# A change to a kernel

A Trainium2 kernel in Tile for eight cores. Each change is traced through the code before it is run; then its result is given, and at the end why.

## The inputs

From the reference program:

~~~python
D_MODEL = 1024
BATCH = 1
SEQ = 256
DEPTH = 1
MEM_LEN = 256
NORM_EPS = 1e-6
SSD_HEAD_DIM = 64
SSD_HEADS = D_MODEL // SSD_HEAD_DIM
SSD_INNER = SSD_HEADS * SSD_HEAD_DIM
SSD_GROUPS = 4
SSD_HEADS_PER_GROUP = SSD_HEADS // SSD_GROUPS
SSD_STATE = 128
SSD_CONV = 4
SSD_CHUNK = 128
SSD_CONV_CH = SSD_INNER + 2 * SSD_GROUPS * SSD_STATE
FOX_HEAD_DIM = 128
FOX_HEADS = D_MODEL // FOX_HEAD_DIM
FOX_INNER = FOX_HEADS * FOX_HEAD_DIM
Q_BLOCK = 128
N_BRANCH = 2
IN_SPLITS = (SSD_INNER, SSD_CONV_CH, SSD_HEADS, FOX_INNER, FOX_INNER, FOX_INNER, FOX_HEADS, N_BRANCH * D_MODEL)
IN_COLS = sum(IN_SPLITS)
X_HEADS = 4
X_HEAD_DIM = D_MODEL // X_HEADS
N_EXPERTS = 32
TOP_K = 4
D_EXPERT = D_MODEL
SWIGLU_ALPHA = 1.702
SWIGLU_LIMIT = 7.0
EXPERT_BLOCK = 128
kernel_name = 'hybrid_ssd_fox_moe_layer'
~~~

The reference program's inputs, by name, type and shape, before any split over the cores:

~~~text
x: bfloat16 [1, 256, 1024]
mem: bfloat16 [1, 256, 1024]
norm_mix_g: bfloat16 [1, 1024]
w_in: bfloat16 [1, 1024, 8216]
conv_w: bfloat16 [1, 4, 2048]
conv_b: bfloat16 [1, 2048]
dt_bias: bfloat16 [1, 16]
a_log: bfloat16 [1, 16]
d_skip: bfloat16 [1, 16]
ssd_norm_g: bfloat16 [1, 1024]
w_ssd_branch: bfloat16 [1, 1024, 1024]
b_forget: bfloat16 [1, 8]
w_fox_branch: bfloat16 [1, 1024, 1024]
b_gates: bfloat16 [1, 2, 1024]
w_out: bfloat16 [1, 1024, 1024]
norm_cross_g: bfloat16 [1, 1024]
norm_mem_g: bfloat16 [1, 1024]
w_cross_q: bfloat16 [1, 1024, 1024]
w_cross_kv: bfloat16 [1, 1024, 2048]
w_cross_o: bfloat16 [1, 1024, 1024]
norm_ffn_g: bfloat16 [1, 1024]
w_router: bfloat16 [1, 1024, 32]
b_router: bfloat16 [1, 32]
w_expert_in: bfloat16 [1, 32, 1024, 2048]
b_expert_in: bfloat16 [1, 32, 2048]
w_expert_out: bfloat16 [1, 32, 1024, 1024]
b_expert_out: bfloat16 [1, 32, 1024]
norm_final_g: bfloat16 [1024]
~~~

## The kernel

This version passes the check below. Parts that the changes do not touch are left out, as marked.

~~~python
import contextlib
from concourse import mybir
import concourse.bass as bass
from concourse.alu_op_type import AluOpType as A
AF = mybir.ActivationFunctionType
BF = mybir.dt.bfloat16
F16 = mybir.dt.float16
F32 = mybir.dt.float32
CORES = ("core_a", "core_b", "hbm")
G8 = [list(range(8))]
NEG = -1.0e30
EPS = 1e-6
def input_shard_spec():
    return {
        "w_ssd_branch": (None, None, CORES),
        "w_fox_branch": (None, None, CORES),
        "w_out": (None, None, CORES),
        "w_cross_q": (None, None, ("core_a", "core_b")),
        "w_cross_o": (None, None, CORES),
        "w_expert_in": (None, CORES, None, None),
        "b_expert_in": (None, CORES, None),
        "w_expert_out": (None, CORES, None, None),
# ... lines 23 to 30 left out
def kernel(tc, ins, outs):
    nc = tc.nc
    pe, act, dve, pool, sp = nc.tensor, nc.scalar, nc.vector, nc.gpsimd, nc.sync
# ... lines 34 to 36 left out
    uid = [0]
    def nm(p):
        uid[0] += 1
        return f"{p}{uid[0]}"
    bulk = []
    DEPTH = 4
    def after(a, b):
        tc.add_manual_dep(a.ins, b.ins.name, mybir.DependencyInfo(mybir.DependencyClass.Sync, mybir.DependencyReason.DATA), reason="bound the bulk loads in flight")
    def bulk_load(dst, src):
        d = sp.dma_start(out=dst, in_=src)
        if len(bulk) >= DEPTH:
            after(d, bulk[-DEPTH])
        bulk.append(d)
    RING = 14
    stack = contextlib.ExitStack()
    def gather_all(i, dst, src, pattern, sizes=None):
        inc = cc.remote_dma_broadcast_einops(dst, src, remote_sem=cc.sems[i], repeat=pattern, sizes=sizes)
        cc.wait_inc(cc.sems[i], inc, acquire=[dst])
    with (
        tc.sbuf_pool(name="cst", bufs=1) as cst,
# ... lines 57 to 60 left out
    ):
        def bank(cols, dt=F32):
            return pp.tile([128, cols], dt, tag="b", name=nm("ps"))
        TAGS = {
            "x_sb": "S1", "yall": "S1", "ow0": "S1",
            "oall": "S5", "ow1": "S5", "h1a": "S4", "oxg": "S4",
            "oP": "R1", "oPG": "R2", "oPT": "D1",
            "fall": "S2", "rec": "S2",
            "mall": "S3", "fo": "S3",
            "uT": "S7", "xgT": "S7",
            "mem_sb": "S8", "wqT": "S8", "un": "S8",
            "mT": "S9", "part": "S9",
            "mqk": "S10", "sq2": "S10",
            "usq0": "R1", "msq0": "R1", "sgf": "R1",
            "usq1": "R2", "msq1": "R2", "sqf": "R2",
# ... lines 76 to 89 left out
        def T(shape, dt, name):
            return sb.tile(shape, dt, name=name, tag=TAGS.get(name, name))
        def ring(shape):
            return wex.tile(shape, BF, tag="w", name=nm("w"), bufs=RING)
        x_sb = T([128, 2, 1024], BF, "x_sb")
        xv = ins["x"][0].rearrange("(t p) d -> p t d", p=128)
        sp.dma_start(out=x_sb[:, 0], in_=xv[:, 0])
# ... lines 97 to 99 left out
        w_in = ins["w_in"][0]
        def wseg(dst, col):
            bulk_load(dst, w_in[:, col].rearrange("(k p) c -> p k c", p=128))
        grp = spid // 2
# ... lines 104 to 126 left out
        w_gt, w_fs = rC[:, 0:2], rC[:, 2:4]
# ... lines 128 to 131 left out
        w_kv = ring([128, 8, 512])
# ... lines 133 to 139 left out
        w_out = rE[:, 2048:3072].rearrange("p (k c) -> p k c", k=8)
        w_o = rE[:, 3072:4096].rearrange("p (k c) -> p k c", k=8)
        bulk_load(w_out, ins["w_out"][0].rearrange("(p k) c -> p k c", p=128))
        xc = T([128, 2, 128], BF, "xc")
        sp.dma_start(out=xc[:], in_=ins["x"][0][:, bass.ds(spid * 128, 128)].rearrange("(t p) d -> p t d", p=128))
# ... lines 145 to 147 left out
        b1t = T([16, 4, 128], BF, "b1t")
        sp.dma_start(out=b1t[:], in_=ins["b_expert_in"][0].rearrange("e (c p) -> c e p", p=128))
        b2t = T([4, 1024], BF, "b2t")
        sp.dma_start(out=b2t[:], in_=ins["b_expert_out"][0])
        gfin = T([32, 1024], BF, "gfin")
        sp.dma_start(out=gfin[:], in_=ins["norm_final_g"][None, :].to_broadcast([32, 1024]))
        def const(shape, dt, name):
            return cst.tile(shape, dt, name=name)
        id16 = const([128, 128], F16, "id16")
        pool.memset(id16[:], 0.0)
        pool.affine_select(out=id16[:], in_=id16[:], compare_op=A.not_equal, fill=1.0, base=0, pattern=[[-1, 128]], channel_multiplier=1)
        mhalf = const([128, 2], F32, "mhalf")
# ... lines 160 to 166 left out
        gcol = T([128, 32], F32, "gcol")
        pg8 = bank(8, BF)
        pe.transpose(pg8[:], g8[:], idb[0:8, 0:8])
        dve.tensor_copy(gcol[:, 0:8], pg8[:])
        def norm_transpose(src, gc, name):
            ss = T([128, 2], F32, name + "ss")
            dgx = T([128, 2, 128], F16, name + "dgx")
            dstT = T([128, 8, 256], F16, name + "T")
            sq0 = T([128, 1024], BF, name + "sq0")
            sq1 = T([128, 1024], BF, name + "sq1")
            act.activation(sq0[:], src[:, 0], AF.Square, accum_out=ss[:, 0:1])
            dve.scalar_tensor_tensor(out=sq1[:], in0=src[:, 1], scalar=1.0, in1=src[:, 1], op0=A.mult, op1=A.mult, accum_out=ss[:, 1:2])
            dve.tensor_scalar(out=ss[:], in0=ss[:], scalar1=1.0 / 1024, scalar2=EPS, op0=A.mult, op1=A.add)
            pool.tensor_tensor(out=ss[:], in0=ss[:], in1=mhalf[:], op=A.pow)
            for t in range(2):
                dve.tensor_scalar(out=dgx[:, t], in0=id16[:], scalar1=ss[:, t : t + 1], scalar2=None, op0=A.mult)
            for h in range(2):
                for t in range(2):
                    pt = bank(512)
                    for k in range(4):
                        kk = h * 4 + k
                        pe.matmul(pt[:, k * 128 : (k + 1) * 128], lhsT=src[:, t, kk * 128 : (kk + 1) * 128], rhs=dgx[:, t], start=(k == 0), stop=(k == 3))
                    if h == 1 and t == 0:
                        for k in range(4):
                            act.activation(dstT[:, 4 + k, 0:128], pt[:, k * 128 : (k + 1) * 128], AF.Copy, scale=gcol[:, gc + 4 + k : gc + 5 + k])
                    else:
                        dve.tensor_tensor(
                            out=dstT[:, h * 4 : h * 4 + 4, t * 128 : (t + 1) * 128],
                            in0=pt[:].rearrange("p (k f) -> p k f", k=4),
                            in1=gcol[:, gc + h * 4 : gc + h * 4 + 4].unsqueeze(2).to_broadcast([128, 4, 128]),
                            op=A.mult,
                        )
            return dstT
# ... lines 200 to 205 left out
        U, ONE = uone[:, 0:128], uone[:, 128:256]
# ... lines 207 to 217 left out
        gssd = T([128, 128], BF, "gssd")
        pool.dma_start(out=gssd[:], in_=ins["ssd_norm_g"][0:1, :].to_broadcast([128, 128]))
        g24 = T([24, 128], BF, "g24")
        for i, n in enumerate(("norm_mem_g", "norm_cross_g", "norm_ffn_g")):
            pool.dma_start(out=g24[i * 8 : i * 8 + 8], in_=ins[n][0].rearrange("(k p) -> k p", p=128))
        b_r = T([128, 32], BF, "b_r")
        pool.dma_start(out=b_r[:], in_=ins["b_router"][0:1, :].to_broadcast([128, 32]))
        iot = const([128, 64], F32, "iot")
        pool.iota(iot[:], pattern=[[1, 64]], base=1, channel_multiplier=0, allow_small_or_imprecise_dtypes=True)
        fold = const([128, 2, 32], F16, "fold")
        pool.memset(fold[:], 0.0)
        f16 = const([128, 16], F32, "f16")
        dve.reduce_sum(out=f16[:], in_=id16[:].rearrange("p (r a) -> p a r", r=8), axis=mybir.AxisListType.X)
        for i in range(2):
            dve.tensor_copy(fold[:, i, 16 * i : 16 * i + 16], f16[:])
        thr = const([128, 3], F32, "thr")
        for i in range(3):
            pool.memset(thr[:, i : i + 1], 64.5 * (i + 1))
        ind = const([16, 4, 2, 2, 64], BF, "ind")
        pool.memset(ind[:], 0.0)
        pool.affine_select(out=ind[:], in_=ind[:], compare_op=A.not_equal, fill=1.0, base=0, pattern=[[-2, 4], [-8, 2], [-1, 2], [0, 64]], channel_multiplier=1)
        sel2 = const([4, 4, 64], BF, "sel2")
        pool.memset(sel2[:], 0.0)
        pool.affine_select(out=sel2[:], in_=sel2[:], compare_op=A.not_equal, fill=1.0, base=0, pattern=[[-1, 4], [0, 64]], channel_multiplier=1)
        id8 = const([128, 128], F16, "id8")
        dve.tensor_scalar(out=id8[:], in0=id16[:], scalar1=0.125, scalar2=None, op0=A.mult)
        id2 = const([128, 128], BF, "id2")
# ... lines 245 to 250 left out
        yall = T([128, 8, 256], F16, "yall")
        fall = T([128, 8, 256], F16, "fall")
        mall = T([128, 8, 256], F16, "mall")
        h1a = T([128, 8, 256], F16, "h1a")
        oall = T([128, 8, 256], F16, "oall")
        h2a = T([128, 8, 256], F16, "h2a")
        cc = stack.enter_context(tc.collective(replica_groups=G8, shared_outs=[ssa[:], yall[:], fall[:], mall[:], h1a[:], oall[:], h2a[:]], sems=7))
# ... lines 258 to 348 left out
        act.copy(xtok[:], xt_ps[:].rearrange("p (t f) -> p t f", t=2))
        def ab(t, i, j):
            return ahl[:, t, i, j : j + 1].to_broadcast([128, 128])
        Gm = T([128, 2, 384], F16, "Gm")
# ... lines 353 to 369 left out
        py = [bank(256), bank(256)]
# ... lines 371 to 389 left out
        tg = T([128, 2, 256], F32, "tg")
# ... lines 391 to 433 left out
        pe.transpose(pg24[:], g24[:], idb[0:24, 0:24])
        dve.tensor_copy(gcol[:, 8:32], pg24[:])
        memT = norm_transpose(mem_sb, 8, "m")
        kT = T([128, 2, 256], F16, "kT")
        vm = T([128, 2, 256], F16, "vm")
        for c in range(2):
            ps = bank(256)
            for k in range(8):
                pe.matmul(ps[:], lhsT=w_kv[:, k, c * 128 : (c + 1) * 128], rhs=memT[:, k], start=(k == 0), stop=(k == 7))
            act.copy(kT[:, c], ps[:])
        pe.transpose(ptT[:, 0:128], pf[:, 0, 0:128], id16[:])
        pe.transpose(ptT[:, 128:256], pf[:, 1, 0:128], id16[:])
        pe.transpose(ptT[:, 256:384], pf[:, 1, 128:256], id16[:])
        dve.tensor_copy(pT[:], ptT[:])
        pe.matmul(po[:], lhsT=v_sb[:, 0], rhs=pT[:, 0:256], start=True, stop=False)
        pe.matmul(po[:, 128:256], lhsT=v_sb[:, 1], rhs=pT[:, 256:384], start=False, stop=True)
        yf = T([128, 256], F16, "yf")
        dve.tensor_copy(yf[:], po[:])
        gather_all(2, fall[:], yf[:], "R (a b) f -> S (R a) b f", {"b": 8})
        for t in range(2):
            ps = bank(256)
            for k in range(8):
                pe.matmul(ps[:], lhsT=memT[:, k, t * 128 : (t + 1) * 128], rhs=w_kv[:, k, 256:512], start=(k == 0), stop=(k == 7))
            act.copy(vm[:, t], ps[:])
        wqT = T([128, 2, 1024], BF, "wqT")
        for c in range(2):
            ps = bank(1024, BF)
            for k in range(8):
                pe.transpose(ps[:, k * 128 : (k + 1) * 128], w_q[:, k, c * 128 : (c + 1) * 128], idb[:])
            (act.copy if c == 0 else dve.tensor_copy)(wqT[:, c], ps[:])
        mqk = T([128, 8, 256], F16, "mqk")
        for k in range(8):
            ps = bank(256)
            for c in range(2):
                pe.matmul(ps[:], lhsT=wqT[:, c, k * 128 : (k + 1) * 128], rhs=kT[:, c], start=(c == 0), stop=(c == 1))
            if k % 2 == 0:
                dve.tensor_scalar(out=mqk[:, k], in0=ps[:], scalar1=gcol[:, 16 + k : 17 + k], scalar2=None, op0=A.mult)
            else:
                act.activation(mqk[:, k], ps[:], AF.Copy, scale=gcol[:, 16 + k : 17 + k])
        wrg = T([128, 8, 32], F16, "wrg")
        for k in range(8):
            dve.tensor_scalar(out=wrg[:, k], in0=w_r[:, k], scalar1=gcol[:, 24 + k : 25 + k], scalar2=None, op0=A.mult)
        mg = T([128, 2, 256], F32, "mg")
        for i, ysrc in enumerate((yall, fall)):
            ps = bank(256)
            for k in range(8):
                pe.matmul(ps[:], lhsT=w_fs[:, i, k], rhs=ysrc[:, k], start=(k == 0), stop=(k == 7))
            dve.scalar_tensor_tensor(out=mg[:, i], in0=tg[:, i], scalar=1.0, in1=ps[:], op0=A.add, op1=A.mult)
        mrg = T([128, 256], F16, "mrg")
        dve.tensor_tensor(out=mrg[:], in0=mg[:, 0], in1=mg[:, 1], op=A.add)
        gather_all(3, mall[:], mrg[:], "R (a b) f -> S (R a) b f", {"b": 8})
        ph = bank(256)
        for t in range(2):
            pe.matmul(ph[:, t * 128 : (t + 1) * 128], lhsT=xc[:, t], rhs=id2[:], start=(t == 0), stop=False)
        for k in range(8):
            pe.matmul(ph[:], lhsT=w_out[:, k], rhs=mall[:, k], start=False, stop=(k == 7))
        h1T = T([128, 256], F32, "h1T")
        h1s = T([128, 256], F16, "h1s")
        act.mul(h1s[:], ph[:], 0.5)
        dve.tensor_scalar(out=h1T[:], in0=ph[:], scalar1=0.5, scalar2=None, op0=A.mult)
        gather_all(4, h1a[:], h1s[:], "R p f -> S p R f")
        half = (pid % 2) * 128
        h1h = T([128, 8, 128], F16, "h1h")
        dve.tensor_copy(h1h[:], h1a[:, :, bass.ds(half, 128)])
        sqh = T([128, 8, 128], BF, "sqh")
        act.activation(sqh[:], h1h[:], AF.Square)
        psq = bank(1)
        for k in range(8):
            pe.matmul(psq[:], lhsT=sqh[:, k], rhs=uone[:, 255:256], start=(k == 0), stop=(k == 7))
        rq = T([128, 1], F32, "rq")
        dve.tensor_scalar(out=rq[:], in0=psq[:], scalar1=1.0 / 1024, scalar2=EPS, op0=A.mult, op1=A.add)
        pool.tensor_tensor(out=rq[:], in0=rq[:], in1=mhalf[:, 0:1], op=A.pow)
        rq2 = T([128, 2], F32, "rq2")
        dve.tensor_scalar(out=rq2[:, 0:1], in0=rq[:], scalar1=1.0 / 16, scalar2=None, op0=A.mult)
        ps = bank(256)
        for k in range(8):
            pe.matmul(ps[:], lhsT=h1h[:, k], rhs=mqk[:, k], start=(k == 0), stop=(k == 7))
        mxc = T([128, 2], F32, "mxc")
        dve.reduce_max(out=mxc[:, 0:1], in_=ps[:], axis=mybir.AxisListType.X)
        dve.tensor_scalar(out=mxc[:, 0:1], in0=mxc[:, 0:1], scalar1=rq2[:, 0:1], scalar2=-1.0, op0=A.mult, op1=A.mult)
        pc_ = T([128, 256], F16, "pc_")
        act.activation(pc_[:], ps[:], AF.Exp, bias=mxc[:, 0:1], scale=rq2[:, 0:1], accum_out=mxc[:, 1:2])
        dve.reciprocal(mxc[:, 1:2], mxc[:, 1:2])
        dve.tensor_scalar(out=pc_[:], in0=pc_[:], scalar1=mxc[:, 1:2], scalar2=None, op0=A.mult)
# ... lines 518 to 539 left out
        w1d = ins["w_expert_in"][0]
        w2d = ins["w_expert_out"][0]
        order = []
# ... lines 543 to 545 left out
        chunks = {}
        def chunk(key):
            if key not in chunks:
                kind, e, j = key
                if kind == 1:
                    w = ring([128, 8, 2, 256])
                    src = w1d[e].rearrange("(k p) (h x c) -> p k h x c", p=128, h=2, x=4)[:, :, :, j]
                    for h in range(2):
                        for k in range(0, 8, 4):
                            bulk_load(w[:, k : k + 4, h], src[:, k : k + 4, h])
                else:
                    w = ring([128, 4, 1024])
                    n = 1 if key == order[-1] else 2
                    for i in range(0, 4, n):
                        bulk_load(w[:, i : i + n], w2d[e, j * 512 + i * 128 : j * 512 + (i + n) * 128].rearrange("(k p) d -> p k d", p=128))
                chunks[key] = w
            return chunks[key]
        for key in order[:RING]:
# ... lines 564 to 578 left out
        un = T([128, 2, 8, 128], F16, "un")
        for t in range(2):
            put = bank(1024, F16)
            for k in range(8):
                pe.transpose(put[:, k * 128 : (k + 1) * 128], h2a[:, k, t * 128 : (t + 1) * 128], id16[:])
            if t == 0:
                dve.tensor_copy(un[:, t].rearrange("p k f -> p (k f)"), put[:])
            else:
                act.copy(un[:, t].rearrange("p k f -> p (k f)"), put[:])
        def onehot(dst, at, by):
            for t in range(2):
                for e in range(4):
                    dve.tensor_scalar(out=dst[:, t, e], in0=iot[:], scalar1=at[:, t, e : e + 1], scalar2=by[:, t, e : e + 1], op0=A.is_equal, op1=A.mult)
        r2 = T([128, 2], F32, "r2")
        dve.tensor_scalar(out=r2[:], in0=ps2[:], scalar1=1.0 / 1024, scalar2=EPS, op0=A.mult, op1=A.add)
        pool.tensor_tensor(out=r2[:], in0=r2[:], in1=mhalf[:], op=A.pow)
        lg = T([128, 2, 32], F32, "lg")
        m8 = T([128, 2, 8], F32, "m8")
        nm0 = T([128, 2], F32, "nm0")
        den = T([128, 2], F32, "den")
# ... lines 599 to 601 left out
        mk4b = T([128, 2, 4], BF, "mk4b")
        gt4 = T([128, 2, 4], F32, "gt4")
# ... lines 604 to 614 left out
        for t in range(2):
            dve.scalar_tensor_tensor(out=gt4[:, t], in0=e4[:, t], scalar=den[:, t : t + 1], in1=mk4[:, t], op0=A.mult, op1=A.mult)
        pe.matmul(ptk[:, 0:4], lhsT=U, rhs=mk4b[:, 0], start=True, stop=True)
        pe.matmul(ptk[:, 4:8], lhsT=ONE, rhs=mk4b[:, 0], start=True, stop=False)
        pe.matmul(ptk[:, 4:8], lhsT=U, rhs=mk4b[:, 1], start=False, stop=True)
        pos = T([128, 2, 4], F32, "pos")
        dve.tensor_tensor(out=pos[:], in0=ptk[:].rearrange("p (t e) -> p t e", t=2), in1=mk4[:], op=A.mult)
        pcn = bank(4)
        for t in range(2):
            pe.matmul(pcn[:], lhsT=ONE, rhs=mk4b[:, t], start=(t == 0), stop=(t == 1))
        cmx = T([128, 1], F32, "cmx")
        dve.reduce_max(out=cmx[:], in_=pcn[:], axis=mybir.AxisListType.X)
        more = T([128, 3], F32, "more")
        dve.tensor_tensor(out=more[:], in0=cmx[:].to_broadcast([128, 3]), in1=thr[:], op=A.is_gt)
        nmore = T([128, 1], F32, "nmore")
        dve.reduce_sum(out=nmore[:], in_=more[:], axis=mybir.AxisListType.X)
        nint = T([128, 1], mybir.dt.int32, "nint")
        dve.tensor_copy(nint[:], nmore[:])
        P1 = T([128, 2, 4, 64], F16, "P1")
        PG = T([128, 2, 4, 64], F16, "PG")
        onehot(P1, pos, r2[:].unsqueeze(2).to_broadcast([128, 2, 4]))
        onehot(PG, pos, gt4)
        xgT = T([128, 8, 256], F16, "xgT")
        for k in range(8):
            ps = bank(256)
            for t in range(2):
                pe.matmul(ps[:], lhsT=un[:, t, k], rhs=P1[:, t].rearrange("p e s -> p (e s)"), start=(t == 0), stop=(t == 1))
            if k % 2 == 0:
                dve.tensor_scalar(out=xgT[:, k], in0=ps[:], scalar1=gcol[:, 24 + k : 25 + k], scalar2=None, op0=A.mult)
            else:
                act.activation(xgT[:, k], ps[:], AF.Copy, scale=gcol[:, 24 + k : 25 + k])
        pgt = bank(512, F16)
        for q in range(2):
            for t in range(2):
                pe.transpose(pgt[:, (q * 2 + t) * 128 : (q * 2 + t + 1) * 128], PG[:, t, 2 * q : 2 * q + 2].rearrange("p e s -> p (e s)"), id16[:])
        PGT = T([128, 2, 256], F16, "PGT")
        act.copy(PGT[:], pgt[:].rearrange("p (q f) -> p q f", q=2))
        aT = {e: T([128, 8, 64], F16, f"aT{e}") for e in range(4)}
        glt = [T([128, 3, 2, 128], F32, f"glt{i}") for i in range(2)]
        ysbs = [T([128, 1024], F16, f"ysb{q}") for q in range(2)]
        ow = [T([128, 2048], BF, f"ow{i}") for i in range(2)]
        oP = T([128, 2, 4, 64], F16, "oP")
        oPG = T([128, 2, 4, 64], F16, "oPG")
        oPT = T([128, 2, 256], F16, "oPT")
        oxg = T([128, 8, 256], F16, "oxg")
        opos = T([128, 2, 4], F32, "opos")
        def up(e):
            for jj in range(2):
                ps = bank(512)
                for j2 in range(2):
                    j = jj * 2 + j2
                    w1 = chunk((1, e, j))
                    pj = ps[:, j2 * 256 : (j2 + 1) * 256]
                    pe.matmul(pj, lhsT=b1t[:, e], rhs=ind[:, j].rearrange("p h c s -> p (h c s)"), start=True, stop=False)
                    for h in range(2):
                        for c in range(2):
                            i = h * 2 + c
                            for k in range(8):
                                pe.matmul(pj[:, i * 64 : (i + 1) * 64], lhsT=w1[:, k, h, c * 128 : (c + 1) * 128], rhs=xgT[:, k, e * 64 : (e + 1) * 64], start=False, stop=(i == 3 and k == 7))
                pv = ps[:].rearrange("p (j h f) -> p j h f", j=2, h=2)
                gl, tt, ln = (glt[jj][:, i] for i in range(3))
                dve.tensor_scalar(out=gl, in0=pv[:, :, 0], scalar1=7.0, scalar2=0.5, op0=A.min, op1=A.mult)
                act.activation(tt, gl, AF.Tanh, scale=1.702)
                dve.tensor_scalar(out=ln, in0=pv[:, :, 1], scalar1=7.0, scalar2=-7.0, op0=A.min, op1=A.max)
                dve.scalar_tensor_tensor(out=gl, in0=tt, scalar=1.0, in1=gl, op0=A.add, op1=A.mult)
                dve.scalar_tensor_tensor(out=aT[e][:, jj * 4 : jj * 4 + 4].rearrange("p (j c) s -> p j (c s)", j=2), in0=ln, scalar=1.0, in1=gl, op0=A.add, op1=A.mult)
        def down(q):
            yp = [bank(512), bank(512)]
            for d in range(2):
                pe.matmul(yp[d][:], lhsT=sel2[:, 2 * q : 2 * q + 2].rearrange("p e s -> p (e s)"), rhs=b2t[:, d * 512 : (d + 1) * 512], start=True, stop=False)
            for j in range(2):
                for k in range(4):
                    for d in range(2):
                        for i in range(2):
                            e = 2 * q + i
                            pe.matmul(yp[d][i * 64 : i * 64 + 64, :], lhsT=aT[e][:, j * 4 + k], rhs=chunk((2, e, j))[:, k, d * 512 : (d + 1) * 512], start=False, stop=(j == 1 and k == 3))
            for d in range(2):
                dve.tensor_copy(ysbs[q][:, d * 512 : d * 512 + 256], yp[d][:, 0:256])
                act.copy(ysbs[q][:, d * 512 + 256 : d * 512 + 512], yp[d][:, 256:512])
        def scatter(q):
            for d in range(2):
                for t in range(2):
                    pe.matmul(po_[t][d][:], lhsT=PGT[:, q, t * 128 : (t + 1) * 128], rhs=ysbs[q][:, d * 512 : (d + 1) * 512], start=False, stop=(q == 1))
        up(0)
        up(1)
        down(0)
        for key in order:
            chunk(key)
        with tc.issue_after(bulk[-1].ins):
            extra = nc.values_load(nint[0:1, 0:1], min_val=0, max_val=3)
        with tc.If(extra > 0, preferred_fallthrough_block=False):
            dve.tensor_copy(opos[:], pos[:])
            with tc.For_i(0, extra, 1):
                dve.tensor_scalar(out=opos[:], in0=opos[:], scalar1=-64.0, scalar2=None, op0=A.add)
                onehot(oP, opos, r2[:].unsqueeze(2).to_broadcast([128, 2, 4]))
                onehot(oPG, opos, gt4)
                for k in range(8):
                    ps = bank(256)
                    for t in range(2):
                        pe.matmul(ps[:], lhsT=un[:, t, k], rhs=oP[:, t].rearrange("p e s -> p (e s)"), start=(t == 0), stop=(t == 1))
                    dve.tensor_scalar(out=oxg[:, k], in0=ps[:], scalar1=gcol[:, 24 + k : 25 + k], scalar2=None, op0=A.mult)
                ogt = bank(512, F16)
                for q in range(2):
                    for t in range(2):
                        pe.transpose(ogt[:, (q * 2 + t) * 128 : (q * 2 + t + 1) * 128], oPG[:, t, 2 * q : 2 * q + 2].rearrange("p e s -> p (e s)"), id16[:])
                dve.tensor_copy(oPT[:], ogt[:].rearrange("p (q f) -> p q f", q=2))
                turn = 0
                for q in range(2):
                    for e in (2 * q, 2 * q + 1):
                        w1v = w1d[e].rearrange("(k p) (h x c) -> p k h x c", p=128, h=2, x=8)
                        for j in range(8):
                            w = ow[turn % 2][:].rearrange("p (k h c) -> p k h c", k=8, h=2)
                            turn += 1
                            for h in range(2):
                                sp.dma_start(out=w[:, :, h], in_=w1v[:, :, h, j])
                            ps = bank(128)
                            pe.matmul(ps[:], lhsT=b1t[:, e], rhs=ind[:, j // 2, :, j % 2], start=True, stop=False)
                            for h in range(2):
                                for k in range(8):
                                    pe.matmul(ps[:, h * 64 : h * 64 + 64], lhsT=w[:, k, h], rhs=oxg[:, k, e * 64 : (e + 1) * 64], start=False, stop=(h == 1 and k == 7))
                            gl, tt, ln = (glt[0][:, i, 0, 0:64] for i in range(3))
                            dve.tensor_scalar(out=gl, in0=ps[:, 0:64], scalar1=7.0, scalar2=0.5, op0=A.min, op1=A.mult)
                            act.activation(tt, gl, AF.Tanh, scale=1.702)
                            dve.tensor_scalar(out=ln, in0=ps[:, 64:128], scalar1=7.0, scalar2=-7.0, op0=A.min, op1=A.max)
                            dve.scalar_tensor_tensor(out=gl, in0=tt, scalar=1.0, in1=gl, op0=A.add, op1=A.mult)
                            dve.scalar_tensor_tensor(out=aT[2 + e % 2][:, j], in0=ln, scalar=1.0, in1=gl, op0=A.add, op1=A.mult)
                    yp = [bank(512), bank(512)]
                    for d in range(2):
                        pe.matmul(yp[d][:], lhsT=sel2[:, 2 * q : 2 * q + 2].rearrange("p e s -> p (e s)"), rhs=b2t[:, d * 512 : (d + 1) * 512], start=True, stop=False)
                    for e in (2 * q, 2 * q + 1):
                        o = (e - 2 * q) * 64
                        for j in range(4):
                            w = ow[turn % 2][:].rearrange("p (k d) -> p k d", k=2)
                            turn += 1
                            sp.dma_start(out=w, in_=w2d[e, j * 256 : (j + 1) * 256].rearrange("(k p) d -> p k d", p=128))
                            for k in range(2):
                                for d in range(2):
                                    pe.matmul(yp[d][o : o + 64, :], lhsT=aT[2 + e % 2][:, j * 2 + k], rhs=w[:, k, d * 512 : (d + 1) * 512], start=False, stop=(j == 3 and k == 1))
                    for d in range(2):
                        dve.tensor_copy(ysbs[1][:, d * 512 : (d + 1) * 512], yp[d][:])
                    for k in range(8):
                        ps = bank(256)
                        pe.matmul(ps[:], lhsT=ysbs[1][:, k * 128 : (k + 1) * 128], rhs=oPT[:, q], start=True, stop=True)
                        dve.scalar_tensor_tensor(out=h2a[:, k], in0=ps[:], scalar=8.0, in1=h2a[:, k], op0=A.mult, op1=A.add)
        po_ = [[bank(512) for _ in range(2)] for _ in range(2)]
        for t in range(2):
            for k in range(8):
                pe.matmul(po_[t][k // 4][:, (k % 4) * 128 : (k % 4) * 128 + 128], lhsT=h2a[:, k, t * 128 : (t + 1) * 128], rhs=id8[:], start=(k % 4 == 0), stop=False)
        scatter(0)
        up(2)
        up(3)
        down(1)
        scatter(1)
        part = T([128, 2, 2, 512], F16, "part")
        for d in range(2):
            dve.tensor_copy(part[:, d, 0], po_[0][d][:])
            act.copy(part[:, d, 1], po_[1][d][:])
        rec = T([128, 2, 2, 512], F16, "rec")
        fo = T([128, 2, 2, 512], BF, "fo")
        yo = T([32, 2, 512], BF, "yo")
        with tc.collective(replica_groups=G8, shared_outs=[rec[:], fo[:]], sems=4) as cc:
            incs = []
            for d in range(2):
                incs.append(cc.remote_dma_broadcast_einops(rec[:, d], part[:, d], remote_sem=cc.sems[d], rearrange="R (S a) t f -> S (R a) t f"))
            pr = [bank(512), bank(512)]
            ssf = T([32, 4], F32, "ssf")
            sqf = T([32, 2, 512], BF, "sqf")
            sgf = T([32, 2, 512], F16, "sgf")
            for d in range(2):
                cc.wait_inc(cc.sems[d], incs[d], acquire=[rec[:, d]])
                for t in range(2):
                    pe.matmul(pr[d][0:32, :], lhsT=fold[:, t], rhs=rec[:, d, t], start=(t == 0), stop=(t == 1))
                act.activation(sqf[:, d], pr[d][0:32, :], AF.Square, scale=1.0 / 32, accum_out=ssf[:, d : d + 1])
                dve.tensor_tensor(out=sgf[:, d], in0=pr[d][0:32, :], in1=gfin[:, d * 512 : (d + 1) * 512], op=A.mult)
            dve.scalar_tensor_tensor(out=ssf[:, 2:3], in0=ssf[:, 0:1], scalar=EPS, in1=ssf[:, 1:2], op0=A.add, op1=A.add)
            pool.tensor_tensor(out=ssf[:, 3:4], in0=ssf[:, 2:3], in1=mhalf[0:32, 0:1], op=A.pow)
            for d in range(2):
                dve.tensor_scalar(out=yo[:, d], in0=sgf[:, d], scalar1=ssf[:, 3:4], scalar2=None, op0=A.mult)
                incs.append(cc.remote_dma_broadcast_einops(fo[:, d], yo[:, d], remote_sem=cc.sems[2 + d], repeat="R (t a) f -> S (R a) t f", sizes={"t": 2}))
            for d in range(2):
                cc.wait_inc(cc.sems[2 + d], incs[2 + d], acquire=[fo[:, d]])
                (sp if d == 0 else act).dma_start(out=out[0].rearrange("(t p) (d f) -> p d t f", p=128, d=2)[:, d], in_=fo[:, d])
~~~

## The check

Each version is built for the chip and then run in the instruction-level simulator with its race detector on. The run must end, and the outputs must be finite and agree with the reference within bounds. A version can fail by a data race, a semaphore race, a deadlock, NaN or inf, wrong values, a read of memory that it has not written, or a refusal by the build. The simulator fills memory that was never written with NaN and refuses most reads of bytes that still belong to an earlier tile. Tile gives a tile its slot at its first write; tiles of one tag take their slots in the order in which the code first writes them, while other ready work may be reordered; a deadlock over slots is found when the kernel is built.

## Change 1, to the kernel above

~~~diff
--- before.py
+++ after.py
@@ -222,7 +222,7 @@
             pool.dma_start(out=g24[i * 8 : i * 8 + 8], in_=ins[n][0].rearrange("(k p) -> k p", p=128))
         b_r = T([128, 32], BF, "b_r")
         pool.dma_start(out=b_r[:], in_=ins["b_router"][0:1, :].to_broadcast([128, 32]))
-        iot = const([128, 64], F32, "iot")
+        iot = const([128, 64], F16, "iot")
         pool.iota(iot[:], pattern=[[1, 64]], base=1, channel_multiplier=0, allow_small_or_imprecise_dtypes=True)
         fold = const([128, 2, 32], F16, "fold")
         pool.memset(fold[:], 0.0)
@@ -434,13 +434,6 @@
         pe.transpose(pg24[:], g24[:], idb[0:24, 0:24])
         dve.tensor_copy(gcol[:, 8:32], pg24[:])
         memT = norm_transpose(mem_sb, 8, "m")
-        kT = T([128, 2, 256], F16, "kT")
-        vm = T([128, 2, 256], F16, "vm")
-        for c in range(2):
-            ps = bank(256)
-            for k in range(8):
-                pe.matmul(ps[:], lhsT=w_kv[:, k, c * 128 : (c + 1) * 128], rhs=memT[:, k], start=(k == 0), stop=(k == 7))
-            act.copy(kT[:, c], ps[:])
         pe.transpose(ptT[:, 0:128], pf[:, 0, 0:128], id16[:])
         pe.transpose(ptT[:, 128:256], pf[:, 1, 0:128], id16[:])
         pe.transpose(ptT[:, 256:384], pf[:, 1, 128:256], id16[:])
@@ -450,6 +443,24 @@
         yf = T([128, 256], F16, "yf")
         dve.tensor_copy(yf[:], po[:])
         gather_all(2, fall[:], yf[:], "R (a b) f -> S (R a) b f", {"b": 8})
+        mg = T([128, 2, 256], F32, "mg")
+        def branch(i, src):
+            ps = bank(256)
+            for k in range(8):
+                pe.matmul(ps[:], lhsT=w_fs[:, i, k], rhs=src[:, k], start=(k == 0), stop=(k == 7))
+            dve.scalar_tensor_tensor(out=mg[:, i], in0=tg[:, i], scalar=1.0, in1=ps[:], op0=A.add, op1=A.mult)
+        branch(0, yall)
+        kT = T([128, 2, 256], F16, "kT")
+        vm = T([128, 2, 256], F16, "vm")
+        for c in range(2):
+            ps = bank(256)
+            for k in range(8):
+                pe.matmul(ps[:], lhsT=w_kv[:, k, c * 128 : (c + 1) * 128], rhs=memT[:, k], start=(k == 0), stop=(k == 7))
+            act.copy(kT[:, c], ps[:])
+        branch(1, fall)
+        mrg = T([128, 256], F16, "mrg")
+        dve.tensor_tensor(out=mrg[:], in0=mg[:, 0], in1=mg[:, 1], op=A.add)
+        gather_all(3, mall[:], mrg[:], "R (a b) f -> S (R a) b f", {"b": 8})
         for t in range(2):
             ps = bank(256)
             for k in range(8):
@@ -461,6 +472,16 @@
             for k in range(8):
                 pe.transpose(ps[:, k * 128 : (k + 1) * 128], w_q[:, k, c * 128 : (c + 1) * 128], idb[:])
             (act.copy if c == 0 else dve.tensor_copy)(wqT[:, c], ps[:])
+        ph = bank(256)
+        for t in range(2):
+            pe.matmul(ph[:, t * 128 : (t + 1) * 128], lhsT=xc[:, t], rhs=id2[:], start=(t == 0), stop=False)
+        for k in range(8):
+            pe.matmul(ph[:], lhsT=w_out[:, k], rhs=mall[:, k], start=False, stop=(k == 7))
+        h1T = T([128, 256], F32, "h1T")
+        h1s = T([128, 256], F16, "h1s")
+        act.mul(h1s[:], ph[:], 0.5)
+        dve.tensor_scalar(out=h1T[:], in0=ph[:], scalar1=0.5, scalar2=None, op0=A.mult)
+        gather_all(4, h1a[:], h1s[:], "R p f -> S p R f")
         mqk = T([128, 8, 256], F16, "mqk")
         for k in range(8):
             ps = bank(256)
@@ -473,30 +494,14 @@
         wrg = T([128, 8, 32], F16, "wrg")
         for k in range(8):
             dve.tensor_scalar(out=wrg[:, k], in0=w_r[:, k], scalar1=gcol[:, 24 + k : 25 + k], scalar2=None, op0=A.mult)
-        mg = T([128, 2, 256], F32, "mg")
-        for i, ysrc in enumerate((yall, fall)):
-            ps = bank(256)
-            for k in range(8):
-                pe.matmul(ps[:], lhsT=w_fs[:, i, k], rhs=ysrc[:, k], start=(k == 0), stop=(k == 7))
-            dve.scalar_tensor_tensor(out=mg[:, i], in0=tg[:, i], scalar=1.0, in1=ps[:], op0=A.add, op1=A.mult)
-        mrg = T([128, 256], F16, "mrg")
-        dve.tensor_tensor(out=mrg[:], in0=mg[:, 0], in1=mg[:, 1], op=A.add)
-        gather_all(3, mall[:], mrg[:], "R (a b) f -> S (R a) b f", {"b": 8})
-        ph = bank(256)
-        for t in range(2):
-            pe.matmul(ph[:, t * 128 : (t + 1) * 128], lhsT=xc[:, t], rhs=id2[:], start=(t == 0), stop=False)
-        for k in range(8):
-            pe.matmul(ph[:], lhsT=w_out[:, k], rhs=mall[:, k], start=False, stop=(k == 7))
-        h1T = T([128, 256], F32, "h1T")
-        h1s = T([128, 256], F16, "h1s")
-        act.mul(h1s[:], ph[:], 0.5)
-        dve.tensor_scalar(out=h1T[:], in0=ph[:], scalar1=0.5, scalar2=None, op0=A.mult)
-        gather_all(4, h1a[:], h1s[:], "R p f -> S p R f")
         half = (pid % 2) * 128
         h1h = T([128, 8, 128], F16, "h1h")
         dve.tensor_copy(h1h[:], h1a[:, :, bass.ds(half, 128)])
         sqh = T([128, 8, 128], BF, "sqh")
         act.activation(sqh[:], h1h[:], AF.Square)
+        ps = bank(256)
+        for k in range(8):
+            pe.matmul(ps[:], lhsT=h1h[:, k], rhs=mqk[:, k], start=(k == 0), stop=(k == 7))
         psq = bank(1)
         for k in range(8):
             pe.matmul(psq[:], lhsT=sqh[:, k], rhs=uone[:, 255:256], start=(k == 0), stop=(k == 7))
@@ -505,9 +510,6 @@
         pool.tensor_tensor(out=rq[:], in0=rq[:], in1=mhalf[:, 0:1], op=A.pow)
         rq2 = T([128, 2], F32, "rq2")
         dve.tensor_scalar(out=rq2[:, 0:1], in0=rq[:], scalar1=1.0 / 16, scalar2=None, op0=A.mult)
-        ps = bank(256)
-        for k in range(8):
-            pe.matmul(ps[:], lhsT=h1h[:, k], rhs=mqk[:, k], start=(k == 0), stop=(k == 7))
         mxc = T([128, 2], F32, "mxc")
         dve.reduce_max(out=mxc[:, 0:1], in_=ps[:], axis=mybir.AxisListType.X)
         dve.tensor_scalar(out=mxc[:, 0:1], in0=mxc[:, 0:1], scalar1=rq2[:, 0:1], scalar2=-1.0, op0=A.mult, op1=A.mult)
@@ -585,10 +587,10 @@
                 dve.tensor_copy(un[:, t].rearrange("p k f -> p (k f)"), put[:])
             else:
                 act.copy(un[:, t].rearrange("p k f -> p (k f)"), put[:])
-        def onehot(dst, at, by):
+        def onehot(dst, at, by, engs):
             for t in range(2):
                 for e in range(4):
-                    dve.tensor_scalar(out=dst[:, t, e], in0=iot[:], scalar1=at[:, t, e : e + 1], scalar2=by[:, t, e : e + 1], op0=A.is_equal, op1=A.mult)
+                    engs[t].tensor_scalar(out=dst[:, t, e], in0=iot[:], scalar1=at[:, t, e : e + 1], scalar2=by[:, t, e : e + 1], op0=A.is_equal, op1=A.mult)
         r2 = T([128, 2], F32, "r2")
         dve.tensor_scalar(out=r2[:], in0=ps2[:], scalar1=1.0 / 1024, scalar2=EPS, op0=A.mult, op1=A.add)
         pool.tensor_tensor(out=r2[:], in0=r2[:], in1=mhalf[:], op=A.pow)
@@ -619,21 +621,10 @@
         pe.matmul(ptk[:, 4:8], lhsT=U, rhs=mk4b[:, 1], start=False, stop=True)
         pos = T([128, 2, 4], F32, "pos")
         dve.tensor_tensor(out=pos[:], in0=ptk[:].rearrange("p (t e) -> p t e", t=2), in1=mk4[:], op=A.mult)
-        pcn = bank(4)
-        for t in range(2):
-            pe.matmul(pcn[:], lhsT=ONE, rhs=mk4b[:, t], start=(t == 0), stop=(t == 1))
-        cmx = T([128, 1], F32, "cmx")
-        dve.reduce_max(out=cmx[:], in_=pcn[:], axis=mybir.AxisListType.X)
-        more = T([128, 3], F32, "more")
-        dve.tensor_tensor(out=more[:], in0=cmx[:].to_broadcast([128, 3]), in1=thr[:], op=A.is_gt)
-        nmore = T([128, 1], F32, "nmore")
-        dve.reduce_sum(out=nmore[:], in_=more[:], axis=mybir.AxisListType.X)
-        nint = T([128, 1], mybir.dt.int32, "nint")
-        dve.tensor_copy(nint[:], nmore[:])
         P1 = T([128, 2, 4, 64], F16, "P1")
         PG = T([128, 2, 4, 64], F16, "PG")
-        onehot(P1, pos, r2[:].unsqueeze(2).to_broadcast([128, 2, 4]))
-        onehot(PG, pos, gt4)
+        onehot(P1, pos, r2[:].unsqueeze(2).to_broadcast([128, 2, 4]), (dve, dve))
+        onehot(PG, pos, gt4, (pool, pool))
         xgT = T([128, 8, 256], F16, "xgT")
         for k in range(8):
             ps = bank(256)
@@ -643,6 +634,19 @@
                 dve.tensor_scalar(out=xgT[:, k], in0=ps[:], scalar1=gcol[:, 24 + k : 25 + k], scalar2=None, op0=A.mult)
             else:
                 act.activation(xgT[:, k], ps[:], AF.Copy, scale=gcol[:, 24 + k : 25 + k])
+        mk32 = T([128, 2, 32], BF, "mk32")
+        pcn = bank(32)
+        for t in range(2):
+            dve.tensor_scalar(out=mk32[:, t], in0=lg[:, t], scalar1=m8[:, t, 3:4], scalar2=None, op0=A.is_ge)
+            pe.matmul(pcn[:], lhsT=ONE, rhs=mk32[:, t], start=(t == 0), stop=(t == 1))
+        cmx = T([128, 1], F32, "cmx")
+        dve.reduce_max(out=cmx[:], in_=pcn[:], axis=mybir.AxisListType.X)
+        more = T([128, 3], F32, "more")
+        dve.tensor_tensor(out=more[:], in0=cmx[:].to_broadcast([128, 3]), in1=thr[:], op=A.is_gt)
+        nmore = T([128, 1], F32, "nmore")
+        dve.reduce_sum(out=nmore[:], in_=more[:], axis=mybir.AxisListType.X)
+        nint = T([128, 1], mybir.dt.int32, "nint")
+        dve.tensor_copy(nint[:], nmore[:])
         pgt = bank(512, F16)
         for q in range(2):
             for t in range(2):
@@ -658,6 +662,10 @@
         oPT = T([128, 2, 256], F16, "oPT")
         oxg = T([128, 8, 256], F16, "oxg")
         opos = T([128, 2, 4], F32, "opos")
+        po_ = [[bank(512) for _ in range(2)] for _ in range(2)]
+        for t in range(2):
+            for k in range(8):
+                pe.matmul(po_[t][k // 4][:, (k % 4) * 128 : (k % 4) * 128 + 128], lhsT=h2a[:, k, t * 128 : (t + 1) * 128], rhs=id8[:], start=(k % 4 == 0), stop=False)
         def up(e):
             for jj in range(2):
                 ps = bank(512)
@@ -698,68 +706,6 @@
         up(0)
         up(1)
         down(0)
-        for key in order:
-            chunk(key)
-        with tc.issue_after(bulk[-1].ins):
-            extra = nc.values_load(nint[0:1, 0:1], min_val=0, max_val=3)
-        with tc.If(extra > 0, preferred_fallthrough_block=False):
-            dve.tensor_copy(opos[:], pos[:])
-            with tc.For_i(0, extra, 1):
-                dve.tensor_scalar(out=opos[:], in0=opos[:], scalar1=-64.0, scalar2=None, op0=A.add)
-                onehot(oP, opos, r2[:].unsqueeze(2).to_broadcast([128, 2, 4]))
-                onehot(oPG, opos, gt4)
-                for k in range(8):
-                    ps = bank(256)
-                    for t in range(2):
-                        pe.matmul(ps[:], lhsT=un[:, t, k], rhs=oP[:, t].rearrange("p e s -> p (e s)"), start=(t == 0), stop=(t == 1))
-                    dve.tensor_scalar(out=oxg[:, k], in0=ps[:], scalar1=gcol[:, 24 + k : 25 + k], scalar2=None, op0=A.mult)
-                ogt = bank(512, F16)
-                for q in range(2):
-                    for t in range(2):
-                        pe.transpose(ogt[:, (q * 2 + t) * 128 : (q * 2 + t + 1) * 128], oPG[:, t, 2 * q : 2 * q + 2].rearrange("p e s -> p (e s)"), id16[:])
-                dve.tensor_copy(oPT[:], ogt[:].rearrange("p (q f) -> p q f", q=2))
-                turn = 0
-                for q in range(2):
-                    for e in (2 * q, 2 * q + 1):
-                        w1v = w1d[e].rearrange("(k p) (h x c) -> p k h x c", p=128, h=2, x=8)
-                        for j in range(8):
-                            w = ow[turn % 2][:].rearrange("p (k h c) -> p k h c", k=8, h=2)
-                            turn += 1
-                            for h in range(2):
-                                sp.dma_start(out=w[:, :, h], in_=w1v[:, :, h, j])
-                            ps = bank(128)
-                            pe.matmul(ps[:], lhsT=b1t[:, e], rhs=ind[:, j // 2, :, j % 2], start=True, stop=False)
-                            for h in range(2):
-                                for k in range(8):
-                                    pe.matmul(ps[:, h * 64 : h * 64 + 64], lhsT=w[:, k, h], rhs=oxg[:, k, e * 64 : (e + 1) * 64], start=False, stop=(h == 1 and k == 7))
-                            gl, tt, ln = (glt[0][:, i, 0, 0:64] for i in range(3))
-                            dve.tensor_scalar(out=gl, in0=ps[:, 0:64], scalar1=7.0, scalar2=0.5, op0=A.min, op1=A.mult)
-                            act.activation(tt, gl, AF.Tanh, scale=1.702)
-                            dve.tensor_scalar(out=ln, in0=ps[:, 64:128], scalar1=7.0, scalar2=-7.0, op0=A.min, op1=A.max)
-                            dve.scalar_tensor_tensor(out=gl, in0=tt, scalar=1.0, in1=gl, op0=A.add, op1=A.mult)
-                            dve.scalar_tensor_tensor(out=aT[2 + e % 2][:, j], in0=ln, scalar=1.0, in1=gl, op0=A.add, op1=A.mult)
-                    yp = [bank(512), bank(512)]
-                    for d in range(2):
-                        pe.matmul(yp[d][:], lhsT=sel2[:, 2 * q : 2 * q + 2].rearrange("p e s -> p (e s)"), rhs=b2t[:, d * 512 : (d + 1) * 512], start=True, stop=False)
-                    for e in (2 * q, 2 * q + 1):
-                        o = (e - 2 * q) * 64
-                        for j in range(4):
-                            w = ow[turn % 2][:].rearrange("p (k d) -> p k d", k=2)
-                            turn += 1
-                            sp.dma_start(out=w, in_=w2d[e, j * 256 : (j + 1) * 256].rearrange("(k p) d -> p k d", p=128))
-                            for k in range(2):
-                                for d in range(2):
-                                    pe.matmul(yp[d][o : o + 64, :], lhsT=aT[2 + e % 2][:, j * 2 + k], rhs=w[:, k, d * 512 : (d + 1) * 512], start=False, stop=(j == 3 and k == 1))
-                    for d in range(2):
-                        dve.tensor_copy(ysbs[1][:, d * 512 : (d + 1) * 512], yp[d][:])
-                    for k in range(8):
-                        ps = bank(256)
-                        pe.matmul(ps[:], lhsT=ysbs[1][:, k * 128 : (k + 1) * 128], rhs=oPT[:, q], start=True, stop=True)
-                        dve.scalar_tensor_tensor(out=h2a[:, k], in0=ps[:], scalar=8.0, in1=h2a[:, k], op0=A.mult, op1=A.add)
-        po_ = [[bank(512) for _ in range(2)] for _ in range(2)]
-        for t in range(2):
-            for k in range(8):
-                pe.matmul(po_[t][k // 4][:, (k % 4) * 128 : (k % 4) * 128 + 128], lhsT=h2a[:, k, t * 128 : (t + 1) * 128], rhs=id8[:], start=(k % 4 == 0), stop=False)
         scatter(0)
         up(2)
         up(3)
@@ -772,25 +718,89 @@
         rec = T([128, 2, 2, 512], F16, "rec")
         fo = T([128, 2, 2, 512], BF, "fo")
         yo = T([32, 2, 512], BF, "yo")
-        with tc.collective(replica_groups=G8, shared_outs=[rec[:], fo[:]], sems=4) as cc:
-            incs = []
-            for d in range(2):
-                incs.append(cc.remote_dma_broadcast_einops(rec[:, d], part[:, d], remote_sem=cc.sems[d], rearrange="R (S a) t f -> S (R a) t f"))
-            pr = [bank(512), bank(512)]
-            ssf = T([32, 4], F32, "ssf")
-            sqf = T([32, 2, 512], BF, "sqf")
-            sgf = T([32, 2, 512], F16, "sgf")
-            for d in range(2):
-                cc.wait_inc(cc.sems[d], incs[d], acquire=[rec[:, d]])
+        ssf = T([32, 4], F32, "ssf")
+        sqf = T([32, 2, 512], BF, "sqf")
+        sgf = T([32, 2, 512], F16, "sgf")
+        def finish(store=pool):
+            with tc.collective(replica_groups=G8, shared_outs=[rec[:], fo[:]], sems=4) as cc:
+                incs = []
+                for d in range(2):
+                    incs.append(cc.remote_dma_broadcast_einops(rec[:, d], part[:, d], remote_sem=cc.sems[d], rearrange="R (S a) t f -> S (R a) t f"))
+                pr = [bank(512), bank(512)]
+                for d in range(2):
+                    cc.wait_inc(cc.sems[d], incs[d], acquire=[rec[:, d]])
+                    for t in range(2):
+                        pe.matmul(pr[d][0:32, :], lhsT=fold[:, t], rhs=rec[:, d, t], start=(t == 0), stop=(t == 1))
+                    act.activation(sqf[:, d], pr[d][0:32, :], AF.Square, scale=1.0 / 32, accum_out=ssf[:, d : d + 1])
+                    dve.tensor_tensor(out=sgf[:, d], in0=pr[d][0:32, :], in1=gfin[:, d * 512 : (d + 1) * 512], op=A.mult)
+                dve.scalar_tensor_tensor(out=ssf[:, 2:3], in0=ssf[:, 0:1], scalar=EPS, in1=ssf[:, 1:2], op0=A.add, op1=A.add)
+                pool.tensor_tensor(out=ssf[:, 3:4], in0=ssf[:, 2:3], in1=mhalf[0:32, 0:1], op=A.pow)
+                for d in range(2):
+                    dve.tensor_scalar(out=yo[:, d], in0=sgf[:, d], scalar1=ssf[:, 3:4], scalar2=None, op0=A.mult)
+                    incs.append(cc.remote_dma_broadcast_einops(fo[:, d], yo[:, d], remote_sem=cc.sems[2 + d], repeat="R (t a) f -> S (R a) t f", sizes={"t": 2}))
+                for d in range(2):
+                    cc.wait_inc(cc.sems[2 + d], incs[2 + d], acquire=[fo[:, d]])
+                    store.dma_start(out=out[0].rearrange("(t p) (d f) -> p d t f", p=128, d=2)[:, d], in_=fo[:, d])
+        finish(sp)
+        extra = nc.values_load(nint[0:1, 0:1], engines=[e.engine for e in (pe, dve, act, pool)], min_val=0, max_val=3)
+        def again():
+            dve.tensor_scalar(out=opos[:], in0=opos[:], scalar1=-64.0, scalar2=None, op0=A.add)
+            onehot(oP, opos, r2[:].unsqueeze(2).to_broadcast([128, 2, 4]), (dve, dve))
+            onehot(oPG, opos, gt4, (dve, dve))
+            for k in range(8):
+                ps = bank(256)
                 for t in range(2):
-                    pe.matmul(pr[d][0:32, :], lhsT=fold[:, t], rhs=rec[:, d, t], start=(t == 0), stop=(t == 1))
-                act.activation(sqf[:, d], pr[d][0:32, :], AF.Square, scale=1.0 / 32, accum_out=ssf[:, d : d + 1])
-                dve.tensor_tensor(out=sgf[:, d], in0=pr[d][0:32, :], in1=gfin[:, d * 512 : (d + 1) * 512], op=A.mult)
-            dve.scalar_tensor_tensor(out=ssf[:, 2:3], in0=ssf[:, 0:1], scalar=EPS, in1=ssf[:, 1:2], op0=A.add, op1=A.add)
-            pool.tensor_tensor(out=ssf[:, 3:4], in0=ssf[:, 2:3], in1=mhalf[0:32, 0:1], op=A.pow)
-            for d in range(2):
-                dve.tensor_scalar(out=yo[:, d], in0=sgf[:, d], scalar1=ssf[:, 3:4], scalar2=None, op0=A.mult)
-                incs.append(cc.remote_dma_broadcast_einops(fo[:, d], yo[:, d], remote_sem=cc.sems[2 + d], repeat="R (t a) f -> S (R a) t f", sizes={"t": 2}))
-            for d in range(2):
-                cc.wait_inc(cc.sems[2 + d], incs[2 + d], acquire=[fo[:, d]])
-                (sp if d == 0 else act).dma_start(out=out[0].rearrange("(t p) (d f) -> p d t f", p=128, d=2)[:, d], in_=fo[:, d])
+                    pe.matmul(ps[:], lhsT=un[:, t, k], rhs=oP[:, t].rearrange("p e s -> p (e s)"), start=(t == 0), stop=(t == 1))
+                dve.tensor_scalar(out=oxg[:, k], in0=ps[:], scalar1=gcol[:, 24 + k : 25 + k], scalar2=None, op0=A.mult)
+            ogt = bank(512, F16)
+            for q in range(2):
+                for t in range(2):
+                    pe.transpose(ogt[:, (q * 2 + t) * 128 : (q * 2 + t + 1) * 128], oPG[:, t, 2 * q : 2 * q + 2].rearrange("p e s -> p (e s)"), id16[:])
+            dve.tensor_copy(oPT[:], ogt[:].rearrange("p (q f) -> p q f", q=2))
+            turn = 0
+            for q in range(2):
+                for e in (2 * q, 2 * q + 1):
+                    w1v = w1d[e].rearrange("(k p) (h x c) -> p k h x c", p=128, h=2, x=8)
+                    for j in range(8):
+                        w = ow[turn % 2][:].rearrange("p (k h c) -> p k h c", k=8, h=2)
+                        turn += 1
+                        for h in range(2):
+                            pool.dma_start(out=w[:, :, h], in_=w1v[:, :, h, j])
+                        ps = bank(128)
+                        pe.matmul(ps[:], lhsT=b1t[:, e], rhs=ind[:, j // 2, :, j % 2], start=True, stop=False)
+                        for h in range(2):
+                            for k in range(8):
+                                pe.matmul(ps[:, h * 64 : h * 64 + 64], lhsT=w[:, k, h], rhs=oxg[:, k, e * 64 : (e + 1) * 64], start=False, stop=(h == 1 and k == 7))
+                        gl, tt, ln = (glt[0][:, i, 0, 0:64] for i in range(3))
+                        dve.tensor_scalar(out=gl, in0=ps[:, 0:64], scalar1=7.0, scalar2=0.5, op0=A.min, op1=A.mult)
+                        act.activation(tt, gl, AF.Tanh, scale=1.702)
+                        dve.tensor_scalar(out=ln, in0=ps[:, 64:128], scalar1=7.0, scalar2=-7.0, op0=A.min, op1=A.max)
+                        dve.scalar_tensor_tensor(out=gl, in0=tt, scalar=1.0, in1=gl, op0=A.add, op1=A.mult)
+                        dve.scalar_tensor_tensor(out=aT[2 + e % 2][:, j], in0=ln, scalar=1.0, in1=gl, op0=A.add, op1=A.mult)
+                yp = [bank(512), bank(512)]
+                for d in range(2):
+                    pe.matmul(yp[d][:], lhsT=sel2[:, 2 * q : 2 * q + 2].rearrange("p e s -> p (e s)"), rhs=b2t[:, d * 512 : (d + 1) * 512], start=True, stop=False)
+                for e in (2 * q, 2 * q + 1):
+                    o = (e - 2 * q) * 64
+                    for j in range(4):
+                        w = ow[turn % 2][:].rearrange("p (k d) -> p k d", k=2)
+                        turn += 1
+                        pool.dma_start(out=w, in_=w2d[e, j * 256 : (j + 1) * 256].rearrange("(k p) d -> p k d", p=128))
+                        for k in range(2):
+                            for d in range(2):
+                                pe.matmul(yp[d][o : o + 64, :], lhsT=aT[2 + e % 2][:, j * 2 + k], rhs=w[:, k, d * 512 : (d + 1) * 512], start=False, stop=(j == 3 and k == 1))
+                for d in range(2):
+                    dve.tensor_copy(ysbs[1][:, d * 512 : (d + 1) * 512], yp[d][:])
+                for d in range(2):
+                    for t in range(2):
+                        ps = bank(512)
+                        pe.matmul(ps[:], lhsT=oPT[:, q, t * 128 : (t + 1) * 128], rhs=ysbs[1][:, d * 512 : (d + 1) * 512], start=True, stop=True)
+                        dve.tensor_tensor(out=part[:, d, t], in0=part[:, d, t], in1=ps[:], op=A.add)
+        with tc.If(extra > 0, preferred_fallthrough_block=False):
+            dve.tensor_copy(opos[:], pos[:])
+            again()
+            with tc.If(extra > 1):
+                again()
+                with tc.If(extra > 2):
+                    again()
+            finish()
~~~

### Trace

1. The diff, in order.
 - `iot` changes from F32 to F16, const pool, [128, 64].
 - The block writing `kT` moves below `gather_all(2, ...)`; `mg`, `branch(0)`, `branch(1)`, `mrg` and `gather_all(3)` move up around it. PSUM tag `b`.
 - `ph`, `h1T`, `h1s` and `gather_all(4)` move before `mqk`.
 - The score matmul into `ps` goes before `psq`.
 - `onehot` takes engines; `PG` goes to `pool`.
 - `pcn` grows from 4 to 32 columns over the new `mk32`, after `xgT`.
 - `po_` and its residual matmuls move before `up(0)`, four banks.
 - The prefetch `for key in order` and the overflow block go away from after `down(0)`.
 - The ending becomes `finish(store)`, called as `finish(sp)` and again inside `tc.If`; `again()` runs up to three times before it. Tiles `ssf`, `sqf`, `sgf`, `yo`, `rec`, `fo` and `part` are used by both calls.

2. `iot` in F16. Values run 1 to 64, and F16 holds these integers exactly. The F16 tensor input is compared with F32 `[128, 1]` scalars, and the Trainium skill states that VectorE computes in FP32 internally and converts operands on load. First value 1, middle 32, last 64 all compare exactly with `pos`. Closed by the integer range.

3. `PG` on `pool`. Operands are `iot`, `pos`, `gt4` and `PG`, all SBUF tiles, so the rule that GpSimd has no PSUM access is not touched. `pos` is evacuated from `ptk` by `dve` before use. No fault seen.

4. Moved attention blocks. `branch(0, yall)` reads `tg`, `w_fs` and `yall`; `tg` is created in the part above and `yall` is a gather target. `branch(1, fall)` follows `gather_all(2, fall[:], ...)` in the code. `ph` reads `mall` after `gather_all(3)`. The moved matmul reads `h1h`, written from `h1a`, and `mqk`, both complete by then. Every read still has its writer earlier under the same name. Lines naming the tags of `mg`, `kT`, `h1T` and `sqh` are partly left out, so their slots are not judged.

5. Does the new `pcn` have operands? `mk32[:, t]` compares `lg[:, t]` with `m8[:, t, 3:4]`. Their writers lie in lines left out. `pcn` is [128, 32] F32, 128 bytes, inside one 2 KiB bank. The maximum now covers all 32 experts, so the eight cores, given the same gathered `h2a`, should agree on `extra`. That is needed because `finish()` inside the `If` holds a collective.

6. Banks with `po_` early: four for `po_`, one for a tile of `up`, two for `yp` in `down` makes seven of eight banks. Before the change `up(2)`, `up(3)` and `down(1)` already ran under `po_`. `part` reads release `po_` before `pr` asks for two. The four groups start on separate tiles with `start=(k % 4 == 0)`, and `scatter` adds with `start=False`. Closes.

7. Ring loads. Fourteen slots, with keys `order[:RING]` loaded up front. Later chunks are now created on demand in `up(2)`, `up(3)`, `down(1)`, each after `up(0)`, `up(1)`, `down(0)` in code order, whose reads free early slots. The `order` list is partly left out, but on-demand loading needs only releases from earlier uses. No circular need appears.

8. Overflow arithmetic. The former path added `8.0 * ps` to `h2a`, which `id8` scaled by 0.125. The new one adds `ps` directly to `part[:, d, t]`. `lhsT=oPT[:, q, t * 128 : ...]` gives 128 tokens and `rhs=ysbs[1][:, d * 512 : ...]` 512 columns, matching `part[:, d, t]`. One PSUM input, so the VectorE limit holds. Trip 1 subtracts 64 from `opos`, trip 2 makes it 128, trip 3 makes it 192. Matches `thr` at 64.5, 129, 193.5.

9. Tags across the two `finish` calls. The printed table, not altered by the diff, has `"oP": "R1", "oPG": "R2"` and `"sgf": "R1"` in the line with `usq0` and `msq0`, and `"sqf": "R2"` in the next.
 - Before the change the first writes on R1 ran `usq0`, `msq0`, `oP`, `sgf`: `oP` finished in the `If`, then `sgf` was written in the ending.
 - After the change `finish(sp)` writes `sgf` by `dve.tensor_tensor(out=sgf[:, d], ...)` and `sqf` by `act.activation(sqf[:, d], ...)`. Only then does `again()` write `oP` with `onehot(oP, opos, ...)`. So R1 now runs `usq0`, `msq0`, `sgf`, `oP`.
 - `oP = T(...)` is still called earlier, but a slot is given at the first write, so the call order does not help.

10. Can `oP` get R1? It needs `sgf` released, and a tile's release depends on all its accessors. `sgf` and `sqf` are created once, outside `finish`, so both calls use the same tiles. The last accessors of `sgf` are in the second `finish()`: a `tensor_tensor` write and the read `in0=sgf[:, d]`. That call stands after `again()` in the same `If`.
 - Thus the first `onehot(oP, ...)` waits for the release of `sgf`.
 - The release of `sgf` waits for the second `finish()`.
 - The second `finish()` reads `part`, which `again()` changes using `oPT` and `oxg`, made from `oPG` and `oP`.
 This is a cycle. R2 repeats it with `sqf` and `oPG`. It does not depend on `extra`, since the instructions in the `If` are scheduled whatever the run decides.

11. Would a second buffer remove it? The `bufs` of `sb` are in lines left out. Tags are shared by tiles whose lifetimes follow one another, such as `x_sb`, `yall`, `ow0` on S1, which saves space only with few slots. `T` passes no `bufs`, and `cst` beside it has `bufs=1`. One slot per tag is the likely setting. With two slots `oP` would fit beside `sgf`.

12. Remaining tags, briefly. `rec` on S2 follows `fall`, `fo` on S3 follows `mall`, `oxg` on S4 follows `h1a`, `ow0` and `ow1` follow `yall` and `oall`; in each the older tile's last use comes before the newer one's first write. These close.

13. Second store. `fo` is rewritten by peers while a core's first `out` store may still read it, and `out` is written by `sp` and then `pool`. The ordering rests on the entry of the collective and Tile's tracking, whose code is not printed. At most possible, and only at run time.

14. Weighing. The cycle on R1 and R2 is met on any schedule with one slot per tag, and a deadlock over slots is found when the kernel is built, before any store or wait could go wrong. Values and bank counts otherwise hold. The forecast is a deadlock, first on `oP` waiting for `sgf`.

Verdict before the run: it deadlocks (chance of passing: 7 in 100).

### Result

The version deadlocked.

~~~text
concourse.bass_interp.DeadlockException: Deadlock detected!
Tile oP_1097 (needed by I-1883, InstTensorScalarPtr from kernel.py::593) is waiting for a slot of tag 'R1' of pool 'act' (bufs=1); all of that tag's slots are held by sgf_1840.
Tile oPG_1098 (needed by I-1891, InstTensorScalarPtr from kernel.py::593) is waiting for a slot of tag 'R2' of pool 'act' (bufs=1); all of that tag's slots are held by sqf_1839.
If the tiles on a line above must be live at the same time, raise bufs= for their tag or give some of them another tag.
Core 0, ins I-1900, InstMatmult from kernel.py::753 deadlocked waiting for instruction I-1883, InstTensorScalarPtr from kernel.py::593 to complete in instruction I-1900
Core 0, ins I-1900, InstMatmult from kernel.py::753 deadlocked waiting for instruction I-1885, InstTensorScalarPtr from kernel.py::593 to complete in instruction I-1900
Core 0, ins I-1901, InstMatmult from kernel.py::753 deadlocked waiting for instruction I-1900, InstMatmult from kernel.py::753 to start in instruction I-1901
Core 0, ins I-1902, InstTensorScalarPtr from kernels/tile_own_b
~~~

## Trying a fix

Steps 9 and 10 found it: `sgf_1840` and `sqf_1839`, kept for both `finish` calls, hold single slots R1 and R2, while I-1883 and I-1891 need them for `oP_1097` and `oPG_1098`. The repair removes both holders: squares go to `yo`; scaling reads PSUM.

~~~diff
--- before.py
+++ after.py
@@ -720,6 +720,4 @@
         yo = T([32, 2, 512], BF, "yo")
         ssf = T([32, 4], F32, "ssf")
-        sqf = T([32, 2, 512], BF, "sqf")
-        sgf = T([32, 2, 512], F16, "sgf")
         def finish(store=pool):
             with tc.collective(replica_groups=G8, shared_outs=[rec[:], fo[:]], sems=4) as cc:
@@ -732,10 +730,9 @@
                     for t in range(2):
                         pe.matmul(pr[d][0:32, :], lhsT=fold[:, t], rhs=rec[:, d, t], start=(t == 0), stop=(t == 1))
-                    act.activation(sqf[:, d], pr[d][0:32, :], AF.Square, scale=1.0 / 32, accum_out=ssf[:, d : d + 1])
-                    dve.tensor_tensor(out=sgf[:, d], in0=pr[d][0:32, :], in1=gfin[:, d * 512 : (d + 1) * 512], op=A.mult)
+                    act.activation(yo[:, d], pr[d][0:32, :], AF.Square, scale=1.0 / 32, accum_out=ssf[:, d : d + 1])
                 dve.scalar_tensor_tensor(out=ssf[:, 2:3], in0=ssf[:, 0:1], scalar=EPS, in1=ssf[:, 1:2], op0=A.add, op1=A.add)
                 pool.tensor_tensor(out=ssf[:, 3:4], in0=ssf[:, 2:3], in1=mhalf[0:32, 0:1], op=A.pow)
                 for d in range(2):
-                    dve.tensor_scalar(out=yo[:, d], in0=sgf[:, d], scalar1=ssf[:, 3:4], scalar2=None, op0=A.mult)
+                    dve.scalar_tensor_tensor(out=yo[:, d], in0=pr[d][0:32, :], scalar=ssf[:, 3:4], in1=gfin[:, d * 512 : (d + 1) * 512], op0=A.mult, op1=A.mult)
                     incs.append(cc.remote_dma_broadcast_einops(fo[:, d], yo[:, d], remote_sem=cc.sems[2 + d], repeat="R (t a) f -> S (R a) t f", sizes={"t": 2}))
                 for d in range(2):
~~~

Nothing from `finish` now takes R1 or R2, so `oP` and `oPG` wait only for earlier tiles. No SBUF is added. Each call keeps its two `pr` banks until `yo` is formed, after the four `po_` banks are released, and the multiply has one PSUM input. The square results in `yo` are overwritten before sending. What remains open is a hidden fault in the repeated collective, the nested `If` or the second store. Chance of passing: 72 in 100.

The patched version passed the check.

The pass confirms that with `sgf` and `sqf` gone the build no longer deadlocks; the patched version was not run on a chip. The patch cures the fault for the check and keeps the change's order. It gives up one overlap: the product with `gfin` now waits for `ssf[:, 3:4]`, so both `pr` banks stay held longer. Separate tags in `TAGS` for `sgf` and `sqf` would take 4096 more bytes per partition, untested. The two rewritten uses were not tested apart.

## Why change 1 failed

The rule comes from the check's text: a tile takes its slot at its first write, and tiles of one tag are first written in code order. A slot is free again after the holder's last accessor, here in the second `finish()`. The kernel before the change shares the tags too, but there the overflow block finished with `oP` and `oPG` before the single ending first wrote `sgf` and `sqf`.

On a chip. The build stops while the instructions are being ordered, so no program exists and nothing reaches a chip.

The trace in hindsight. The forecast was right. Steps 9 and 10 decided it: the order of first writes on R1 and R2, and a release of `sgf` that lies behind `again()`. Step 11 rested on left-out lines, "One slot per tag is the likely setting"; the message settles it with `bufs=1`.

Step 8 is false in "Matches `thr` at 64.5, 129, 193.5" at two counts: 129 is not above 129 and 193 is not above 193.5, so each of these gets one trip fewer than its tokens need. The kernel before the change has the same thresholds, and the deadlock does not turn on them.

Step 12 holds for the tags that it lists; it does not treat `oPT` on D1, whose other tiles are not in the printed lines.

Step 13 left the second store open. The patched version keeps both stores and passed, but nothing printed shows whether `extra` was above 0 in that run, so the pass does not show that the second store was run.

To carry over. When an ending that writes a tile on a shared one-slot tag is made callable again after a later block, and both calls use that same tile, list the first writes and the last accessors on that tag in the new code order: another tile of the tag that is first written between the two calls waits for a release that lies behind it.
